# A change to a kernel

A Trainium2 kernel in Tile. Each change is traced through the code before it is run; then its result is given, and at the end why.

## The reference

~~~python
import numpy as np
from scipy.special import erf
def setup_inputs():
    batch, seq, dim = (32, 512, 2048)
    return {'x': np.random.randn(batch, seq, dim).astype(np.float32)}
def reference(x: np.ndarray) -> np.ndarray:
    half_dim = x.shape[-1] // 2
    x1, x2 = (x[..., :half_dim].copy(), x[..., half_dim:].copy())
    gelu_x1 = 0.5 * x1 * (1 + erf(x1 / np.sqrt(2)))
    return (gelu_x1 * x2).astype(np.float32)
import numpy as _np_drawn
_drawn = setup_inputs
def setup_inputs():
    _np_drawn.random.seed(182683824)
    return _drawn()
~~~

## The kernel

This version passes the check below.

~~~python
from contextlib import ExitStack
import concourse.bass as bass
import concourse.tile as tile
from concourse import bass_utils, mybir
from concourse._compat import with_exitstack
GELU = mybir.ActivationFunctionType.Gelu
@with_exitstack
def kernel_body(
    ctx: ExitStack,
    tc: tile.TileContext,
    x: bass.AP,
    out: bass.AP,
):
    nc = tc.nc
    P = nc.NUM_PARTITIONS
    x_flat = x.flatten_outer_dims()
    out_flat = out.flatten_outer_dims()
    n_rows, dim = x_flat.shape
    half = dim // 2
    R = 8
    x_t = x_flat.rearrange("(n p r) d -> n p r d", p=P, r=R)
    o_t = out_flat.rearrange("(n p r) d -> n p r d", p=P, r=R)
    n_tiles = x_t.shape[0]
    x_bufs = [nc.alloc_sbuf_tensor(f"x{k}_tile", [P, R, dim], x.dtype) for k in range(2)]
    o_bufs = [nc.alloc_sbuf_tensor(f"o{k}_tile", [P, R, half], out.dtype) for k in range(2)]
    loaded = [nc.alloc_semaphore(f"loaded{k}") for k in range(2)]
    stored = [nc.alloc_semaphore(f"stored{k}") for k in range(2)]
    gelu_done = nc.alloc_semaphore("gelu_done")
    mul_done = nc.alloc_semaphore("mul_done")
    tail_stored = nc.alloc_semaphore("tail_stored")
    n = {sem.name: 0 for sem in [*loaded, *stored, gelu_done, mul_done, tail_stored]}
    def counted(ins, sem, by):
        ins.then_inc(sem, by)
        n[sem.name] += by
    def load(i, rows, sem):
        counted(
            nc.sync.dma_start(out=x_bufs[i % 2][:, rows, :], in_=x_t[i][:, rows, :]), sem, 16
        )
    def store(queue, i, rows, sem):
        queue.wait_ge(mul_done, n[mul_done.name])
        counted(
            queue.dma_start(out=o_t[i][:, rows, :], in_=o_bufs[i % 2][:, rows, :]), sem, 16
        )
    nc.scalar.preload_act_table(GELU)
    own = nc.sync.dma_start(out=x_bufs[0][:, 0:4, :], in_=x_t[0][:, 0:4, :])
    with tc.tile_critical() as section:
        load(0, slice(4, 8), loaded[0])
        load(1, slice(0, 8), loaded[1])
    tc.declare_no_dep(section, own.ins, reason="it loads other rows")
    tc.close()
    tc.compile()
    for i in range(n_tiles):
        k = i % 2
        last = i == n_tiles - 1
        pieces = i == 0 or last
        steps = ((0, 2), (2, 4), (4, 8)) if pieces else ((0, 5), (5, 8))
        if i >= 2:
            nc.scalar.wait_ge(stored[k], n[stored[k].name])
        for lo, hi in steps:
            rows = slice(lo, hi)
            if lo == (4 if i == 0 else 0):
                nc.scalar.wait_ge(loaded[k], n[loaded[k].name])
            counted(
                nc.scalar.activation(
                    out=o_bufs[k][:, rows, :], in_=x_bufs[k][:, rows, :half], func=GELU
                ),
                gelu_done,
                1,
            )
            nc.vector.wait_ge(gelu_done, n[gelu_done.name])
            counted(
                nc.vector.tensor_mul(
                    out=o_bufs[k][:, rows, :],
                    in0=o_bufs[k][:, rows, :],
                    in1=x_bufs[k][:, rows, half:],
                ),
                mul_done,
                1,
            )
            if pieces and hi % 4 == 0:
                if last:
                    store(nc.sync, i, slice(hi - 4, hi), tail_stored)
                else:
                    store(nc.scalar, i, slice(hi - 4, hi), stored[k])
        if not pieces:
            if i == n_tiles - 2:
                store(nc.sync, i, slice(0, R), tail_stored)
            else:
                store(nc.scalar, i, slice(0, R), stored[k])
        if i + 2 < n_tiles:
            nc.sync.wait_ge(mul_done, n[mul_done.name])
            load(i + 2, slice(0, R), loaded[k])
    nc.scalar.drain()
    for sem in (*loaded, *stored):
        nc.scalar.sem_clear(sem)
    nc.vector.drain()
    nc.vector.sem_clear(gelu_done)
    nc.sync.sem_clear(mul_done)
    nc.sync.wait_ge(tail_stored, n[tail_stored.name]).then_inc(
        tail_stored, -n[tail_stored.name]
    )
_INS = ['x']
_OUTS = [((32, 512, 1024), 'float32')]
def kernel(**inputs):
    import numpy as _np
    import concourse.bacc as _bacc
    import concourse.tile as _tile
    from concourse import mybir as _mybir
    from concourse.bass_utils import run_bass_kernel_spmd as _run
    nc = _bacc.Bacc("TRN2", target_bir_lowering=False, num_devices=1)
    arrays, args = {}, []
    for name in _INS:
        a = _np.ascontiguousarray(inputs[name])
        if a.dtype.kind in "iu":
            a = a.astype(_np.int64)
        arrays[f"in_{name}_dram"] = a
        args.append(nc.dram_tensor(f"in_{name}_dram", a.shape, _mybir.dt.from_np(a.dtype), kind="ExternalInput").ap())
    for i, (shape, dtype) in enumerate(_OUTS):
        dt = _mybir.dt.from_np(_np.dtype(dtype))
        args.append(nc.dram_tensor(f"out_{i}_dram", shape, dt, kind="ExternalOutput").ap())
    with _tile.TileContext(nc) as tc:
        kernel_body(tc, *args)
    r = _run(nc, [arrays], core_ids=[0])
    got = tuple(r.results[0][f"out_{i}_dram"] for i in range(len(_OUTS)))
    return got[0]
~~~

## The check

Each version is built for the chip and then run in the instruction-level simulator with its race detector on. The run must end, and the outputs must be finite and agree with the reference within bounds. A version can fail by a data race, a semaphore race, a deadlock, NaN or inf, wrong values, a read of memory that it has not written, or a refusal by the build. The simulator fills memory that was never written with NaN and refuses most reads of bytes that still belong to an earlier tile. Tile gives a tile its slot at its first write; tiles of one tag take their slots in the order in which the code first writes them, while other ready work may be reordered; a deadlock over slots is found when the kernel is built. The race detector takes semaphore waits and drains, with what follows from them, as order. Queue order serves between TensorE's matmuls and transposes, except in the row-tile case below; on another engine it does not order a compute instruction's write after an earlier compute instruction's read, whatever the distance. It also counts as data races, when nothing orders them, two engines on one PSUM bank and 32-partition quadrant, reads included; two matmuls from different row tiles of one tiling mode into one bank and quadrant; and two Pool instructions in which different Q7 cores both read or both write the same 16 partitions, the cores being counted from each operand's start partition. A wait on an engine's compute instruction covers its earlier compute instructions. Most reads of SBUF or PSUM bytes last written under another tensor's name are refused, padding included.

## Change 1, to the kernel above

~~~diff
--- before.py
+++ after.py
@@ -23,12 +23,13 @@
     n_tiles = x_t.shape[0]
     x_bufs = [nc.alloc_sbuf_tensor(f"x{k}_tile", [P, R, dim], x.dtype) for k in range(2)]
     o_bufs = [nc.alloc_sbuf_tensor(f"o{k}_tile", [P, R, half], out.dtype) for k in range(2)]
+    first = nc.alloc_semaphore("first")
     loaded = [nc.alloc_semaphore(f"loaded{k}") for k in range(2)]
     stored = [nc.alloc_semaphore(f"stored{k}") for k in range(2)]
     gelu_done = nc.alloc_semaphore("gelu_done")
     mul_done = nc.alloc_semaphore("mul_done")
     tail_stored = nc.alloc_semaphore("tail_stored")
-    n = {sem.name: 0 for sem in [*loaded, *stored, gelu_done, mul_done, tail_stored]}
+    n = {sem.name: 0 for sem in [first, *loaded, *stored, gelu_done, mul_done, tail_stored]}
     def counted(ins, sem, by):
         ins.then_inc(sem, by)
         n[sem.name] += by
@@ -41,12 +42,10 @@
         counted(
             queue.dma_start(out=o_t[i][:, rows, :], in_=o_bufs[i % 2][:, rows, :]), sem, 16
         )
-    nc.scalar.preload_act_table(GELU)
-    own = nc.sync.dma_start(out=x_bufs[0][:, 0:4, :], in_=x_t[0][:, 0:4, :])
-    with tc.tile_critical() as section:
+    with tc.tile_critical():
+        load(0, slice(0, 4), first)
         load(0, slice(4, 8), loaded[0])
         load(1, slice(0, 8), loaded[1])
-    tc.declare_no_dep(section, own.ins, reason="it loads other rows")
     tc.close()
     tc.compile()
     for i in range(n_tiles):
@@ -58,7 +57,9 @@
             nc.scalar.wait_ge(stored[k], n[stored[k].name])
         for lo, hi in steps:
             rows = slice(lo, hi)
-            if lo == (4 if i == 0 else 0):
+            if i == 0 and lo == 0:
+                nc.scalar.wait_ge(first, n[first.name])
+            elif lo == 0 or (i == 0 and lo == 4):
                 nc.scalar.wait_ge(loaded[k], n[loaded[k].name])
             counted(
                 nc.scalar.activation(
@@ -77,12 +78,9 @@
                 mul_done,
                 1,
             )
-            if pieces and hi % 4 == 0:
-                if last:
-                    store(nc.sync, i, slice(hi - 4, hi), tail_stored)
-                else:
-                    store(nc.scalar, i, slice(hi - 4, hi), stored[k])
-        if not pieces:
+            if last and hi % 4 == 0:
+                store(nc.sync, i, slice(hi - 4, hi), tail_stored)
+        if not last:
             if i == n_tiles - 2:
                 store(nc.sync, i, slice(0, R), tail_stored)
             else:
@@ -91,7 +89,7 @@
             nc.sync.wait_ge(mul_done, n[mul_done.name])
             load(i + 2, slice(0, R), loaded[k])
     nc.scalar.drain()
-    for sem in (*loaded, *stored):
+    for sem in (first, *loaded, *stored):
         nc.scalar.sem_clear(sem)
     nc.vector.drain()
     nc.vector.sem_clear(gelu_done)
~~~

### Trace

1. Diff hunk by hunk.
 - Hunk 1 adds semaphore `first` and its entry in `n`.
 - Hunk 2 removes `preload_act_table(GELU)`, the Tile-tracked DMA `own` and `declare_no_dep`. The load of `x_bufs[0]` rows 0:4 moves into `tile_critical` on `first`.
 - Hunk 3 makes trip 0, `lo == 0`, wait on `first`. Other waits on `loaded[k]` are rewritten.
 - Hunk 4 changes the stores. Tile 0 is now stored whole by the scalar queue, and the split stores remain only for the last tile.
 - Hunk 5 clears `first` beside `loaded` and `stored`.

2. Shapes. There are 32·512 = 16384 rows, so `n_tiles` = 16384/(128·8) = 16. `x_bufs` take 2·64 KiB and `o_bufs` 2·32 KiB per partition. No buffer is added, so space does not move.

3. Who orders the read of `x_bufs[0]` rows 0:4 now that Tile no longer tracks that load? `load(0, slice(0, 4), first)` counts 16 on `first`, so `n["first"]` = 16. In trip 0, steps are (0,2), (2,4), (4,8). At `lo == 0` the line `nc.scalar.wait_ge(first, n[first.name])` waits for 16. One DMA alone increments `first`, and the Trainium skill's DMA page says the full 16 means all data has landed. Rows 2:4 follow on the same scalar queue behind that wait. The Vector read of `x_bufs[0][:, rows, half:]` comes after `gelu_done`, which an activation behind the wait raises. Rows 0:4 are covered on both engines.

4. Rows 4:8 of tile 0: at `lo == 4` the `elif` is true and scalar waits `loaded[0]` ≥ 16. `load(2)` is written after the steps of trip 0, so `n` is still 16 there. Could `load(2)` help to meet that wait? Sync issues it only after `mul_done` ≥ 3. The third multiply needs `gelu_done` 3, which is behind the very wait in question. Only the intended DMA can meet it.

5. Other trips of the wait. Trip 1 has steps (0,5), (5,8): `lo == 0` waits `loaded[1]` ≥ 16. Trip 2 waits `loaded[0]` ≥ 32, since `load(2)` added 16. Trip 15 uses three pieces: `lo == 0` waits `loaded[1]` on its full count, 8 loads, 128; `lo == 4` does not wait because `i != 0`, and the whole tile came in that one DMA. `load(i+2)` always covers 0:8, so one wait suffices.

6. Do the three critical loads race with one another? They write rows 0:4 and 4:8 of `x_bufs[0]` and all of `x_bufs[1]`, which are disjoint. Each uses its own semaphore, so no partial counts can mix.

7. The overwrite of `x_bufs[0]` by `load(2)`: sync waits `mul_done` ≥ 3, which implies all three multiplies, which imply all three activations and so both initial loads. Earlier writes and reads of the buffer are ordered by this chain. A middle trip, i=6, has the same chain with `mul_done` = 3+6·2 = 15.

8. Stores, first trip. `if last and hi % 4 == 0` is false, then `if not last` enters the else branch: `store(nc.scalar, 0, slice(0, 8), stored[0])`. Scalar waits `mul_done` ≥ 3 and issues; `stored[0]` will be 16. Can this wait block the queue forever? The three activations precede it, and Vector needs only those, so `mul_done` reaches 3.
 Trip 2 waits `stored[0]` ≥ 16 before writing `o_bufs[0]`, and `n` is 16 because only one store was counted. Rows 0:4 of tile 0 are no longer stored separately, but 0:8 includes them.

9. Stores, late trips. Trip 13 stores on scalar to `stored[1]`. Trip 14 takes `i == n_tiles - 2`: sync, `tail_stored`, 16. Trip 15: `hi` = 2 gives nothing, `hi` = 4 stores rows 0:4, `hi` = 8 stores rows 4:8, on sync. `if not last` is false, so nothing is stored twice. `tail_stored` ends at 48, waited in full. Every output tile is written exactly once.

10. Does every wait on a cleared semaphore precede its clear? `first` is waited at 16 on scalar in trip 0 and cleared on scalar at the end; its sole DMA has been seen complete. `loaded[0]` and `loaded[1]` reach their last counts in the scalar waits of trips 14 and 15. `stored[0]` and `stored[1]` have their last increments from trips 12 and 13, waited by scalar at trips 14 and 15. No DMA increments any of these later.
 `mul_done` has two waiters. Scalar's last wait on it is at the store of trip 13, before the activations of trip 15. Sync clears it after waiting for the final count, which depends on those activations. The clear is ordered after both.
 `gelu_done` is waited only by Vector, in full, before Vector clears it.

11. The removed `preload_act_table(GELU)`: can GELU now run on a wrong table? The Trainium skill's ScalarE page states that a missing function gives wrong results without a fault, but that a compiler pass puts a load before every activation needing one. The activations name `func=GELU` explicitly, and a preload is about when the load happens. This costs time on the first activation. The remaining doubt is whether that pass covers instructions emitted after `tc.compile()`; the printed lines contain no sign that it skips them.

12. The Tile part now holds only the critical section. Did the removed code carry a wait needed elsewhere? `own` was awaited by Tile's ending, and `first` replaces that for scalar, with Vector and sync following by steps 3 and 7. `declare_no_dep` named `own`, which is gone, and `section` has no remaining use. The name is not left dangling.

13. In-place multiply: `o_bufs[k]` rows are written by scalar, then read and written by Vector after `gelu_done`. Scalar's next pieces touch other rows. Reuse two tiles later goes through `stored[k]`, which follows the multiplies. Nothing changed there except the count of step 8.

14. Weighing. The riskiest new access is the first activation's read of rows 0:4, closed by `nc.scalar.wait_ge(first, n[first.name])` at 16. The store counts and the clear of `first` also close. Only the table load rests on the compiler pass. The forecast is that the version runs through and matches the reference.

Verdict before the run: it passes the check (chance of passing: 91 in 100).

### Result

The version passed the check. It also gave the right result on a Trainium2 chip.

## Why change 1 passed

A near version read memory that it had not written, or went out of bounds:

~~~text
RuntimeError: Attempt to read data for sbuf tensor x0_tile (id: 6) accessed memory that's uninitialized
~~~

From that version to this one:

~~~diff
--- before.py
+++ after.py
@@ -24,4 +24,5 @@
     x_bufs = [nc.alloc_sbuf_tensor(f"x{k}_tile", [P, R, dim], x.dtype) for k in range(2)]
     o_bufs = [nc.alloc_sbuf_tensor(f"o{k}_tile", [P, R, half], out.dtype) for k in range(2)]
+    first = nc.alloc_semaphore("first")
     loaded = [nc.alloc_semaphore(f"loaded{k}") for k in range(2)]
     stored = [nc.alloc_semaphore(f"stored{k}") for k in range(2)]
@@ -29,5 +30,5 @@
     mul_done = nc.alloc_semaphore("mul_done")
     tail_stored = nc.alloc_semaphore("tail_stored")
-    n = {sem.name: 0 for sem in [*loaded, *stored, gelu_done, mul_done, tail_stored]}
+    n = {sem.name: 0 for sem in [first, *loaded, *stored, gelu_done, mul_done, tail_stored]}
     def counted(ins, sem, by):
         ins.then_inc(sem, by)
@@ -42,10 +43,8 @@
             queue.dma_start(out=o_t[i][:, rows, :], in_=o_bufs[i % 2][:, rows, :]), sem, 16
         )
-    nc.scalar.preload_act_table(GELU)
-    own = nc.sync.dma_start(out=o_bufs[0][:, 0:8, :].rearrange("p r d -> p (r d)").rearrange("p (r d) -> p r d", r=4), in_=x_t[0][:, 0:4, :])
-    with tc.tile_critical() as section:
+    with tc.tile_critical():
+        load(0, slice(0, 4), first)
         load(0, slice(4, 8), loaded[0])
         load(1, slice(0, 8), loaded[1])
-    tc.declare_no_dep(section, own.ins, reason="it loads other rows")
     tc.close()
     tc.compile()
@@ -59,5 +58,7 @@
         for lo, hi in steps:
             rows = slice(lo, hi)
-            if lo == (4 if i == 0 else 0):
+            if i == 0 and lo == 0:
+                nc.scalar.wait_ge(first, n[first.name])
+            elif lo == 0 or (i == 0 and lo == 4):
                 nc.scalar.wait_ge(loaded[k], n[loaded[k].name])
             counted(
@@ -78,10 +79,7 @@
                 1,
             )
-            if pieces and hi % 4 == 0:
-                if last:
-                    store(nc.sync, i, slice(hi - 4, hi), tail_stored)
-                else:
-                    store(nc.scalar, i, slice(hi - 4, hi), stored[k])
-        if not pieces:
+            if last and hi % 4 == 0:
+                store(nc.sync, i, slice(hi - 4, hi), tail_stored)
+        if not last:
             if i == n_tiles - 2:
                 store(nc.sync, i, slice(0, R), tail_stored)
@@ -92,5 +90,5 @@
             load(i + 2, slice(0, R), loaded[k])
     nc.scalar.drain()
-    for sem in (*loaded, *stored):
+    for sem in (first, *loaded, *stored):
         nc.scalar.sem_clear(sem)
     nc.vector.drain()
~~~

The riskiest place is the first read of `x_bufs[0]` rows 0:4 by the trip 0 activations. In the version before the change, the DMA `own` wrote those rows, and no printed semaphore wait covered it. Its protection was likely Tile's tracking and closing before the loop, whose code is not printed. The change moves this load into the critical section as `load(0, slice(0, 4), first)`, which counts 16 on `first`. Scalar then executes `nc.scalar.wait_ge(first, n[first.name])` before its first activation. One DMA alone raises `first`, and the DMA skill page says the full 16 means that all its data has landed. Vector reads the other half of the rows only after `gelu_done`, which an activation behind that wait raises.

The near version shows what writing these rows prevents. Its `own` DMA had `out=o_bufs[0][:, 0:8, :]...`, so tile 0's rows 0:4 went into the output buffer. Its critical section loaded only rows 4:8 of `x_bufs[0]`. The first activation then read rows 0:2, which nothing had written, and the message names `x0_tile` as uninitialized. The rule is the check's: no read of memory never written. The near run proves the need for the write; a version with the load but without the wait on `first` was not run.

The trace in hindsight. The forecast was right. Step 3 decided it, by naming the writer of rows 0:4 and the wait at 16. The counts hold on recount: `mul_done` is 3+6·2 = 15 after trip 6, `loaded[1]` ends at 8·16 = 128, and `tail_stored` ends at 16+32 = 48. Step 12's "`own` was awaited by Tile's ending" rested on code that is not printed. Step 11 left open whether the table-load pass covers activations emitted after `tc.compile()`; the right result on the chip settles this for this kernel.

To carry over. When a buffer's first load moves from a Tile-tracked DMA into a manually counted one, check that it still writes every row the first activation reads, and that each reading engine waits on that load's full count, or on an increment that an instruction behind such a wait raises.
